# A change to a kernel

A Trainium2 kernel in Tile. Each change is traced through the code before it is run; then its result is given, and at the end why.

## The inputs

From the reference program:

~~~python
D_MODEL = 1024
BATCH = 1
SEQ = 128
DEPTH = 2
DEC_BATCH = 1
DEC_SEQ = 512
PAST_LEN = 128
GRID_W = 64
EPS = 1e-6
MLA_HEADS = 8
MLA_NOPE = 64
MLA_ROPE = 32
MLA_QK = MLA_NOPE + MLA_ROPE
MLA_V = 64
MLA_Q_RANK = 384
MLA_KV_RANK = 256
MLA_WIDTH = MLA_HEADS * MLA_V
ROPE_THETA = 10000.0
ATTN_BLOCK = 128
GDN_HEADS = 4
GDN_DK = 128
GDN_DV = 128
GDN_KW = GDN_HEADS * GDN_DK
GDN_VW = GDN_HEADS * GDN_DV
GDN_CHUNK = 64
CONV_W = 5
CM_GROUPS = 4
CM_CHUNK = 128
CM_WIDTH = 512
CM_GW = CM_WIDTH // CM_GROUPS
N_BRANCH = 3
BRANCH_W = 512
SPLIT_SIZES = (MLA_Q_RANK, MLA_KV_RANK, MLA_ROPE, MLA_WIDTH,
               2 * GDN_KW + GDN_VW, 2 * GDN_HEADS, 2 * GDN_HEADS, GDN_VW,
               CM_WIDTH, CM_WIDTH, CM_WIDTH, N_BRANCH * D_MODEL)
D_IN = sum(SPLIT_SIZES)
kernel_name = "hybrid_mla_gdn_chunkmlp_prefix_diffusion_step"
~~~

The reference program's inputs, by name, type and shape:

~~~text
x_prompt: float32 [1, 128, 1024]
x_sample: float32 [1, 512, 1024]
cache_ckv: float32 [1, 2, 128, 256]
cache_krope: float32 [1, 2, 128, 32]
state_gdn: float32 [1, 2, 2, 4, 128, 128]
c: float32 [1, 1024]
c_ctx: float32 [1024]
norm_g: float32 [2, 1024]
w_mod: float32 [2, 1024, 3072]
b_mod: float32 [2, 3072]
w_in: float32 [2, 1024, 7856]
q_a_norm: float32 [2, 384]
w_uq: float32 [2, 384, 768]
kv_a_norm: float32 [2, 256]
w_ukv: float32 [2, 256, 1024]
q_norm: float32 [2, 96]
k_norm: float32 [2, 96]
conv_w: float32 [2, 5, 1536]
a_log: float32 [2, 2, 4]
dt_bias: float32 [2, 2, 4]
gdn_onorm: float32 [2, 128]
cm_ln_g: float32 [2, 512]
cm_ln_b: float32 [2, 512]
w_s: float32 [2, 4, 128, 128]
b_s: float32 [2, 4, 128]
w_branch: float32 [2, 3, 512, 1024]
w_o: float32 [2, 1024, 1024]
~~~

## The kernel

This version passes the check below. Parts that the changes do not touch are left out, as marked.

~~~python
from contextlib import ExitStack
import concourse.bass as bass
import concourse.tile as tile
from concourse import mybir
from concourse._compat import with_exitstack
F32 = mybir.dt.float32
F32R = mybir.dt.float32r
I32 = mybir.dt.int32
AF = mybir.ActivationFunctionType
ALU = mybir.AluOpType
AX = mybir.AxisListType
PSUM = bass.MemoryType.PSUM
P = 128
NT = 640
NL = 512
HF = 320
KM = 8
DEPTH = 2
NB = {"G": 13, "V": 3, "qkv": 8, "C": 5, "D": 6, "ld": 1, "th": 3, "iv": 8, "Q": 8, "R": 12, "raw": 3, "hi": 3, "lo": 3}
EPS = 1e-6
HP = 100000
QK_SCALE = 96.0 ** -0.5
GELU_C = 0.7978845608028654
GELU_A = 0.044715
B_CQ, B_CKV, B_ZA, B_QKV, B_ZB, B_CU, B_CV, B_ZC, B_GL = 0, 3, 5, 9, 21, 25, 29, 33, 37
BLOCK_COLS = (
# ... lines 27 to 30 left out
    + [2736 + 128 * j for j in range(4)]
    + [3248 + 128 * j for j in range(4)]
    + [3760 + 128 * j for j in range(4)]
    + [4272 + 128 * j for j in range(4)]
    + [4784 + 128 * j for j in range(24)]
)
class Kern:
    pass
@with_exitstack
def trunk_kernel(ctx: ExitStack, tc: tile.TileContext, a, o, depth=DEPTH, dump=None):
    nc = tc.nc
    V, S, G, PE = nc.vector, nc.scalar, nc.gpsimd, nc.tensor
    const = ctx.enter_context(tc.tile_pool(name="const", bufs=1))
    lay = ctx.enter_context(tc.tile_pool(name="lay", bufs=2))
    sb = ctx.enter_context(tc.tile_pool(name="sb", bufs=2))
    ps = ctx.enter_context(tc.tile_pool(name="ps", bufs=2, space=PSUM))
    uid = [0]
    def T(shape, tag, dt=F32, bufs=None, pool=None):
        uid[0] += 1
        kw = {} if bufs is None else {"bufs": bufs}
        return (pool or sb).tile(shape, dt, tag=tag, name=f"{tag}_{uid[0]}", **kw)
    def pdense():
        return T([P, 512], "dn", pool=ps, bufs=2)
    def p1():
        return T([P, 512], "mm", pool=ps, bufs=2)
    def p2():
        return T([P, 1024], "p2", pool=ps, bufs=2)
    def X(tag, shape, dt=F32):
        return T(shape, tag, dt, bufs=NB[tag])
    def rsqrt(v, y, w):
        V.tensor_scalar(w.bitcast(I32), v.bitcast(I32), 1, None, ALU.logical_shift_right)
        V.tensor_scalar(y.bitcast(I32), w.bitcast(I32), -1.0, float(0x5F3759DF), ALU.mult, ALU.add)
        for _ in range(3):
            V.tensor_tensor(w, v, y, ALU.mult)
            V.scalar_tensor_tensor(w, w, -0.5, y, ALU.mult, ALU.mult)
            V.scalar_tensor_tensor(y, w, 1.5, y, ALU.add, ALU.mult)
        return y
    def R(shape):
        return X("R", shape)
    def dbg(name, t):
        if dump and name in dump:
            nc.sync.dma_start(dump[name], t)
    def cload(name, shape):
        t = T(shape, "c_" + name, pool=const)
        nc.sync.dma_start(t, a[name])
        return t
    cc = cload("cc", [P, KM, 2])
    ident = cload("ident", [P, P])
    dram = ctx.enter_context(tc.tile_pool(name="dram", bufs=1, space=bass.MemoryType.DRAM))
    xt = [None] * KM
    xsrc = [a["xT"][:, k, :] for k in range(KM)]
    masks = T([P, 2, P], "c_masks", pool=const)
    LE, GE = range(2)
    ones = T([P, P], "c_ones", pool=const)
    V.memset(ones, 1.0)
    strict = T([P, 2, P], "c_strict", F32R, pool=const)
    m01 = T([P, 2], "c_m01", pool=const)
    halves = T([P, 2], "c_halves", pool=const)
    i16 = T([P, 16], "c_i16", pool=const)
    msk16 = T([P, 32], "c_msk16", pool=const)
    cos = T([P, 6, 32], "c_cos", pool=const)
    sin = T([P, 6, 32], "c_sin", pool=const)
    ropeT = T([P, NT], "c_ropeT", pool=const)
    s32 = T([P, KM, 32], "c_s32", pool=const)
    V.memset(s32, 0.0)
    cth = T([P, KM, 2], "c_cth", pool=const)
    S.activation(cth, cc, AF.Tanh, scale=0.5)
    V.scalar_tensor_tensor(cth, cth, 1.0, cc, ALU.add, ALU.mult)
    V.tensor_scalar(s32[:, :, 0:2], cth, 0.5, None, ALU.mult)
    def wload(src):
        w = X("raw", [P, 512])
        nc.sync.dma_start(w[:, 0 : src.shape[1]], src)
        return w
    def split_w(w, hi, lo):
        S.copy(hi, w)
        V.tensor_tensor(lo, w, hi, ALU.subtract)
    def wsplit(src, m=P):
        n = src.shape[1]
        w, hi, lo = wload(src), X("hi", [P, 512], F32R), X("lo", [P, 512], F32R)
        with tc.high_priority(HP):
            split_w(w[:, 0:n], hi[:, 0:n], lo[:, 0:n])
        return [(hi[:, c : c + m], lo[:, c : c + m]) for c in range(0, n, m)]
    def mm3(out, ah, al, bh, bl, start, stop):
        PE.matmul(out, ah, bh, start=start, stop=False)
        PE.matmul(out, ah, bl, start=False, stop=False)
        PE.matmul(out, al, bh, start=False, stop=stop)
    def dense(wk, xh, xl, evac, m=P):
        for hf in range(2):
            acc = pdense()
            cs = slice(hf * HF, hf * HF + HF)
            for k, (wh, wl) in enumerate(wk):
                mm3(acc[0:m, 0:HF], wh, wl, xh[k][:, cs], xl[k][:, cs], k == 0, k == len(wk) - 1)
            with tc.high_priority(HP):
                evac(acc[0:m, 0:HF], hf * HF, hf * HF + HF)
    def dense_side(blocks):
        acc = []
        for n in range(len(blocks)):
            if n == 0:
                acc.append((pdense(), pdense()))
            else:
                p_ = p2()
                acc.append((p_[:, 0:512], p_[:, 512:1024]))
        def run(xh, xl):
            for k in range(KM):
                for (wk, m, evac), ac in zip(blocks, acc):
                    for hf in range(2):
                        cs = slice(hf * HF, hf * HF + HF)
                        mm3(ac[hf][0:m, 0:HF], wk[k][0], wk[k][1], xh[k][:, cs], xl[k][:, cs], k == 0, k == KM - 1)
            for (wk, m, evac), ac in zip(blocks, acc):
                with tc.high_priority(HP):
                    for hf in range(2):
                        evac(ac[hf][0:m, 0:HF], hf * HF, hf * HF + HF)
        return run
    class Mod:
        def __init__(self, l):
            self.l = l
            self.bm = T([P, 24], "bmod", pool=lay)
            nc.sync.dma_start(self.bm, a["b_mod"][l])
            self.ng = T([P, KM], "normg", pool=lay)
            nc.sync.dma_start(self.ng, a["norm_g"][l])
            self.raw = T([P, 24, 2], "mod", pool=lay)
            self.sc = T([P, KM, 2], "scale", pool=lay)
            self.gate = T([P, KM, 2], "gate", pool=lay)
        def groups(self, gs, psum=p2):
            acc = psum()
            for k in range(KM):
                if k and k % 2 == 0:
                    yield
                for i, g in enumerate(gs):
                    w = X("G", [P, 512])
                    nc.sync.dma_start(w, a["w_mod"][self.l, g, k])
                    for h in range(2):
                        q = 2 * i + h
                        PE.matmul(acc[32 * q : 32 * q + 32, 0:256], s32[:, k, :], w[:, 256 * h : 256 * h + 256], start=(k == 0), stop=(k == KM - 1), tile_position=(0, 32 * q))
            rows = T([P, 256], "mrow", bufs=1)
            V.tensor_copy(rows, acc[:, 0:256])
            pm = p1()
            for b in range(2):
                PE.transpose(pm[:, b * P : (b + 1) * P], rows[:, b * P : (b + 1) * P], ident)
            for i, g in enumerate(gs):
                tiles = slice(4 * g, 4 * g + 4)
                m = self.raw[:, tiles, :]
                bc = lambda v: v.unsqueeze(2).broadcast_to([P, 4, 2])
                bm = bc(self.bm[:, tiles]).rearrange("p (h b) c -> p h b c", b=2)
                src = pm[:, 0:256].rearrange("p (b i h c) -> p i h b c", b=2, i=2, h=2)[:, i, :, :, 0:2]
                V.tensor_tensor(m.rearrange("p (h b) c -> p h b c", b=2), src, bm, ALU.add)
                ks = slice(4 * (g % 2), 4 * (g % 2) + 4)
                if g // 2 == 1:
                    V.scalar_tensor_tensor(self.sc[:, ks, :], m, 1.0, bc(self.ng[:, ks]), ALU.add, ALU.mult)
                if g // 2 == 2:
                    V.tensor_scalar(self.gate[:, ks, :], m, 0.25, None, ALU.mult)
            yield
    STREAMS = ((0, NL, 0), (NL, NT, 1))
    def norm_add(k):
        if k == 0:
            nsum[0] = X("C", [P, NT])
        sq = nsum[0] if k == 0 else X("C", [P, NT])
        S.activation(sq, xt[k], AF.Square)
        if 0 < k < KM - 1:
            V.tensor_tensor(nsum[0], nsum[0], sq, ALU.add)
        return sq
    def norm_end(sq):
        pn = p2()
        for n, s_ in enumerate((nsum[0], sq)):
# ... lines 195 to 208 left out
    def make_h(rs, md, k):
        n = X("qkv", [P, NT])
        hi = T([P, NT], f"hh{k}", F32R, bufs=1)
        lo = T([P, NT], f"hl{k}", F32R, bufs=1)
        for c0, c1, s in STREAMS:
            cs, shift = slice(c0, c1), md.raw[:, k, s : s + 1]
            V.scalar_tensor_tensor(n[:, cs], xt[k][:, cs], md.sc[:, k, s : s + 1], rs[:, cs], ALU.mult, ALU.mult)
            S.activation(hi[:, cs], n[:, cs], AF.Identity, bias=shift)
            V.scalar_tensor_tensor(lo[:, cs], n[:, cs], shift, hi[:, cs], ALU.add, ALU.subtract)
        return hi, lo
    def tanh2(psrc, tag="th"):
        t = X("th", [P, HF])
        S.activation(t, psrc, AF.Tanh, scale=0.5)
        return t
    def split2(f):
        hi = X("qkv", [P, NT], F32R)
        S.copy(hi, f)
        lo = X("qkv", [P, NT], F32R)
        V.tensor_tensor(lo, f, hi, ALU.subtract)
        return hi, lo
    def spill(t):
        uid[0] += 1
        d_ = dram.tile([P, NT], F32, tag=f"sp{uid[0]}", name=f"sp{uid[0]}")
        nc.sync.dma_start(d_, t)
        return d_
    mods = []
    nsum = [None]
    def first_weights(l):
        return wsplit(a["w_small"][l], 48), wsplit(a["w_in"][l, B_QKV, 0]) + wsplit(a["w_in"][l, B_QKV, 1])
    def layer(l, md, hh, hl, fill, early):
        K = Kern()
        def lvec(name, shape, src=None):
            t = T(shape, "l_" + name, pool=lay)
            nc.sync.dma_start(t, a[name][l] if src is None else src)
            return t
        def win(b, evac):
            dense(wsplit(a["w_in"][l, b, 0]) + wsplit(a["w_in"][l, b, 1]), hh, hl, evac)
        convw = lvec("conv_w", [P, 12, 5])
        onorm = lvec("gdn_onorm", [P, 1])
        def conv_buf():
            buf = X("C", [P, NT + 8])
            G.memset(buf[:, 0:2], 0.0)
            G.memset(buf[:, 514:518], 0.0)
            G.memset(buf[:, 646:648], 0.0)
            def evac(acc, c0, c1):
                if c0 == 0:
                    S.copy(buf[:, 2:322], acc)
                else:
                    S.copy(buf[:, 322:514], acc[:, 0:192])
                    S.copy(buf[:, 518:646], acc[:, 192:320])
            return buf, evac
        def conv_silu(j, buf, outs):
            cv = X("C", [P, 644])
            S.activation(cv, buf[:, 0:644], AF.Copy, scale=convw[:, j, 0:1])
            for w in range(1, 5):
                V.scalar_tensor_tensor(cv, buf[:, w : w + 644], convw[:, j, w : w + 1], cv, ALU.mult, ALU.add)
            th = X("C", [P, 644])
            S.activation(th, cv, AF.Tanh, scale=0.5)
            V.scalar_tensor_tensor(outs[0], th[:, 0:512], 1.0, cv[:, 0:512], ALU.add, ALU.mult)
            V.scalar_tensor_tensor(outs[1], th[:, 516:644], 1.0, cv[:, 516:644], ALU.add, ALU.mult)
        smallT = X("C", [48, NT])
        begun, ev_q = conv_buf()
        ws, wq = early or first_weights(l)
        dense_side([(ws, 48, lambda acc, c0, c1: V.tensor_copy(smallT[:, c0:c1], acc)), (wq, P, ev_q)])(hh, hl)
        if l == 0:
            late_constants()
        pt = p1()
        for t in range(5):
            PE.transpose(pt[:, 48 * t : 48 * t + 48], smallT[:, t * P : (t + 1) * P], ident[0:48, 0:48])
        tok = T([P, 5, 48], "tok", bufs=1)
        V.tensor_copy(tok, pt[:, 0:240].rearrange("p (a b) -> p a b", b=48))
        nc.sync.dma_start(o["new_krope"][l], tok[:, 4, 0:32])
        alog = lvec("a_log", [P, 8], a["a_log"][l].partition_broadcast(P))
        dtb = lvec("dt_bias", [P, 8], a["dt_bias"][l].partition_broadcast(P))
        nea = T([P, 8], "nea", bufs=1)
        S.activation(nea, alog, AF.Exp)
        V.tensor_scalar(nea, nea, -1.0, None, ALU.mult)
        bc58 = lambda v: v.unsqueeze(1).broadcast_to([P, 5, 8])
        xa = T([P, 5, 8], "g_xa", bufs=1)
        V.tensor_tensor(xa, tok[:, :, 32:40], bc58(dtb), ALU.add)
        ya = T([P, 5, 8], "g_ya", bufs=1)
        S.activation(ya, xa, AF.Abs)
        S.activation(ya, ya, AF.Exp, scale=-1.0)
# ... lines 292 to 297 left out
        acc = T([P, 5, 8], "g_acc", bufs=1)
# ... lines 299 to 322 left out
        E = T([P, 5, 5, 8], "g_E", bufs=1)
# ... lines 324 to 329 left out
        def qkv_head(h, begun=()):
            out = []
            for n, j in enumerate((h, 4 + h, 8 + h)):
                t = X("qkv", [P, 5, P])
                if n < len(begun):
                    buf = begun[n]
                else:
                    buf, evac = conv_buf()
                    win(B_QKV + j, evac)
                conv_silu(j, buf, (t[:, 0:4, :], t[:, 4, :]))
                out.append(t)
            return out
        def gdn_head(h, qT, kT, vT):
# ... lines 343 to 395 left out
            Y = inverse(Bc, br2)
# ... lines 397 to 400 left out
                dbg(f"Yb{l}", Y[1])
            vn = [X("V", [P, 5, P]), X("V", [P, 5, P])]
            z = X("V", [P, 5, P])
            st = []
            for d in range(2):
                s0 = T([P, P], "Q", bufs=NB["Q"])
                nc.sync.dma_start(s0, a["state"][l, d, h])
                st.append(s0)
            zdone = [0] * 5
            def vnew(d, t, rp):
                pvn = p1()
                PE.matmul(pvn[:, 0:P], Y[d][:, t, :], rp, start=True, stop=True)
                vs = None
                if t != (3, 0)[d]:
                    vs = X("Q", [P, P])
                    S.activation(vs, pvn[:, 0:P], AF.Copy, scale=res[:, d, t : t + 1])
                S.activation(vn[d][:, t, :], pvn[:, 0:P], AF.Copy, scale=br2[:, d, t : t + 1])
                return vs
            def att_out(t, acc_z):
                po = p1()
                PE.matmul(po[:, 0:P], at[0][:, t, :], vn[0][:, t, :], start=True, stop=False)
                PE.matmul(po[:, 0:P], at[1][:, t, :], vn[1][:, t, :], start=False, stop=True)
                if acc_z:
                    V.tensor_tensor(z[:, t, :], po[:, 0:P], z[:, t, :], ALU.add)
                else:
                    V.tensor_copy(z[:, t, :], po[:, 0:P])
            for d in range(2):
                vs = vnew(d, 4, vt[:, 4, :])
                pc = p1()
                PE.matmul(pc[:, 0:P], kt_[:, 4, :], vs, start=True, stop=True)
                sc_ = T([P, P], "Q", bufs=NB["Q"])
                S.copy(sc_, pc[:, 0:P])
                nc.sync.dma_start(o["new_state"][l, d, h], sc_)
            att_out(4, False)
            for step in range(4):
                for d in range(2):
                    t = step if d == 0 else 3 - step
                    col = 4 * d + h
                    pks = p1()
                    PE.matmul(pks[:, 0:P], kT[:, t, :], st[d], start=True, stop=True)
                    PE.matmul(pks[:, P : 2 * P], qT[:, t, :], st[d], start=True, stop=True)
                    rp = T([P, P], "Q", bufs=NB["Q"])
                    V.scalar_tensor_tensor(rp, pks[:, 0:P], nE[:, d, t, col : col + 1], vt[:, t, :], ALU.mult, ALU.add)
# ... lines 444 to 480 left out
        def inverse(B, br2):
# ... lines 482 to 492 left out
            MIR = [16 * (j // 16) + 15 - j % 16 for j in range(32)]
# ... lines 494 to 509 left out
            LT = X("iv", [P, 5, 32])
# ... lines 511 to 535 left out
            Y = [X("G", [P, 5, P]), X("G", [P, 5, P])]
            for d in range(2):
                G.memset(Y[d], 0.0)
            YT = X("iv", [P, 5, 64])
# ... lines 540 to 593 left out
        def silu_block(b, tag):
            zt = X(tag, [P, NT])
            def evac(acc, c0, c1):
                th = tanh2(acc)
                V.scalar_tensor_tensor(zt[:, c0:c1], th, 1.0, acc, ALU.add, ALU.mult)
            win(b, evac)
            return zt
        def gelu_block(b, tag):
            gt_ = T([P, NT], tag, bufs=1)
            def evac(acc, c0, c1):
                q_ = X("th", [P, HF])
                S.activation(q_, acc, AF.Square)
                V.scalar_tensor_tensor(q_, q_, 1.0 / GELU_A, acc, ALU.add, ALU.mult)
                S.activation(q_, q_, AF.Tanh, scale=GELU_C * GELU_A)
                V.scalar_tensor_tensor(gt_[:, c0:c1], q_, 1.0, acc, ALU.add, ALU.mult)
            win(b, evac)
            return gt_
        heads = [qkv_head(0, [begun]), qkv_head(1)]
        gd = [gdn_head(0, *heads[0])]
        next(gd[0])
        gd.append(gdn_head(1, *heads[1]))
        next(gd[1])
        next(gd[0])
        next(gd[0], None)
        gv = [gelu_block(B_CV + q, f"ya{q}") for q in range(4)]
        heads.append(qkv_head(2))
        gd.append(gdn_head(2, *heads[2]))
        next(gd[2])
        next(gd[1])
        next(gd[1], None)
        with tc.high_priority(HP):
            vnt = []
            mv = T([P, 5, 2], "mv", bufs=1)
            for t in range(5):
                pt = pdense()
                for q in range(4):
                    PE.transpose(pt[:, q * P : (q + 1) * P], gv[q][:, t * P : (t + 1) * P], ident)
# ... lines 631 to 634 left out
                S.copy(vx, pt)
                vnt.append(vx)
            lv = R([P, 5])
            V.tensor_scalar(lv, mv[:, :, 1], 4.0 * EPS, None, ALU.add)
# ... lines 639 to 641 left out
        cu = [gelu_block(B_CU + q, f"ya{4 + q}") for q in range(4)]
        heads.append(qkv_head(3))
        gd.append(gdn_head(3, *heads[3]))
        next(gd[3])
        next(gd[2])
        next(gd[2], None)
        brC = []
        wsT = X("C", [P, 4, P])
        nc.sync.dma_start(wsT, a["w_sT"][l])
        bsb = X("C", [P, 512])
        nc.sync.dma_start(bsb, a["b_s"][l].partition_broadcast(P))
        lng = lvec("cm_ln_g", [P, 4])
        lnb = lvec("cm_ln_b", [P, 4])
        prs = pdense()
        PE.matmul(prs, ones, wsT.rearrange("p a b -> p (a b)"), start=True, stop=True)
        b2 = X("C", [P, 4, P])
        for q in range(4):
            V.scalar_tensor_tensor(b2[:, q, :], prs[:, q * P : (q + 1) * P], lnb[:, q : q + 1], bsb[:, q * P : (q + 1) * P], ALU.mult, ALU.add)
        lngh = T([P, 4], "lngh", bufs=1)
        V.tensor_scalar(b2, b2, 0.5, None, ALU.mult)
# ... lines 662 to 678 left out
        left = [0]
        def mod_fill():
            if fill:
                next(fill[0])
                left[0] = (left[0] + 1) % 4
                if left[0] == 0:
                    fill.pop(0)
        def branch(n, brs):
            bh, bl = [], []
            for q, f in enumerate(brs):
                if n == 0:
                    mod_fill()
                if n < 2:
                    u = X("ld", [P, NT])
                    nc.sync.dma_start(u, f)
                    f = silu_block((B_ZA, B_ZB)[n] + q, "C")
                    V.tensor_tensor(f, f, u, ALU.mult)
                hi, lo = split2(f)
                bh.append(hi)
                bl.append(lo)
            for m in range(KM):
                if n == 0:
                    mod_fill()
                ga = {}
                def ev1(acc, c0, c1):
                    ga[c0] = X("th", [P, HF])
                    S.activation(ga[c0], acc, AF.Tanh, scale=0.5)
# ... lines 706 to 710 left out
                def ev2(acc, c0, c1):
                    if first:
                        V.scalar_tensor_tensor(y[:, c0:c1], ga[c0], 1.0, acc, ALU.add, ALU.mult)
                    else:
                        V.scalar_tensor_tensor(ga[c0], ga[c0], 1.0, acc, ALU.add, ALU.mult)
                        V.tensor_tensor(y[:, c0:c1], y[:, c0:c1], ga[c0], ALU.add)
# ... lines 717 to 741 left out
                def evac(acc, c0, c1):
                    S.activation(hi[:, c0:c1], acc, AF.Copy, scale=norm[:, j : j + 1])
                    V.scalar_tensor_tensor(lo[:, c0:c1], acc, norm[:, j : j + 1], hi[:, c0:c1], ALU.mult, ALU.subtract)
                    S.activation(sq[:, c0:c1], acc, AF.Square)
                    if tag == "ckv" and c0:
                        S.copy(ckvc[:, j, :], acc[:, 192:320])
# ... lines 748 to 770 left out
        V.tensor_scalar(rkv2, rkv2, 1.0 / 96, None, ALU.mult)
        pt = p1()
        cks = T([P, 2, P], "iv", bufs=NB["iv"])
        for j in range(2):
            V.tensor_scalar(cks[:, j, :], ckvc[:, j, :], kva[:, j : j + 1], None, ALU.mult)
            PE.transpose(pt[:, j * P : (j + 1) * P], cks[:, j, :], ident)
        nck = T([P, 256], "iv", bufs=NB["iv"])
        V.tensor_scalar(nck, pt[:, 0:256], rkv[:, 4:5], None, ALU.mult)
        nc.sync.dma_start(o["new_ckv"][l], nck)
        cch = T([P, 2, P], "iv", bufs=NB["iv"])
        nc.sync.dma_start(cch, a["cache_ckvT"][l])
        cchh = T([P, 2, P], "iv", F32R, bufs=NB["iv"])
        cchl = T([P, 2, P], "iv", F32R, bufs=NB["iv"])
        for j in range(2):
            S.copy(cchh[:, j, :], cch[:, j, :])
            V.tensor_tensor(cchl[:, j, :], cch[:, j, :], cchh[:, j, :], ALU.subtract)
        krt = T([P, 6, 32], "krt", bufs=1)
        V.tensor_copy(krt[:, 0:5, :], tok[:, :, 0:32])
        nc.sync.dma_start(krt[:, 5, :], a["cache_krope"][l])
        ksq = T([P, 6, 32], "ksq", bufs=1)
        V.tensor_tensor(ksq, krt, krt, ALU.mult)
        ssr = T([P, 6], "ssr", bufs=1)
        V.tensor_reduce(ssr, ksq, AX.X, ALU.add)
        V.tensor_scalar(ssr, ssr, 1.0 / 96, EPS, ALU.mult, ALU.add)
        krot = T([P, 6, 32], "krot", bufs=1)
        kv4 = krt.rearrange("p t (a b c) -> p (t a) b c", a=2, b=2)
        ko4 = ksq.rearrange("p t (a b c) -> p (t a) b c", a=2, b=2)
        V.tensor_tensor(krot, krt, kcos, ALU.mult)
        s4 = ksin.rearrange("p t (a b c) -> p (t a) b c", a=2, b=2)
        V.tensor_tensor(ko4[:, :, 0, :], kv4[:, :, 1, :], s4[:, :, 0, :], ALU.mult)
        V.tensor_tensor(ko4[:, :, 1, :], kv4[:, :, 0, :], s4[:, :, 1, :], ALU.mult)
        V.tensor_tensor(krot, krot, ksq, ALU.add)
        brA = []
        def awsplit(src, n):
            w, hi, lo = X("G", [P, 576]), X("G", [P, 576], F32R), X("G", [P, 576], F32R)
            nc.sync.dma_start(w[:, 0:n], src)
            split_w(w[:, 0:n], hi[:, 0:n], lo[:, 0:n])
            return hi, lo
        class Pair:
            pass
        h2 = lambda p_: p_.rearrange("p (a b) -> p a b", b=512)[:, :, 0:HF]
        n2 = lambda t_: t_.rearrange("p (a b) -> p a b", b=HF)
        def prep(hp, pr):
            pr.qT = []
            ss = R([P, 2, 5])
            sq = [X("G", [P, NT]), X("G", [P, NT])]
            for j in range(2):
                wuh, wul = awsplit(a["w_uq"][l, 2 * hp + j], 384)
                pq = p2()
                for hf in range(2):
# ... lines 821 to 884 left out
            for j in range(2):
# ... lines 886 to 892 left out
                kT = X("G", [P, NT])
                S.copy(kT, ptk[:, 0:640])
                S.copy(pr.kTc[:, j, :], ptk[:, 640:768])
                pr.kT.append(kT)
            yield
        def softmax(src, n, pr, j, t, out):
            with tc.high_priority(HP):
                mx = T([P, 1], "mx1", bufs=3)
                V.tensor_reduce(mx, src, AX.X, ALU.max)
                sc_ = pr.scl[:, j, t : t + 1]
                V.scalar_tensor_tensor(mx, mx, -1.0, sc_, ALU.mult, ALU.mult)
                ls = T([P, 1], "ls1", bufs=3)
                S.activation(out, src, AF.Exp, scale=sc_, bias=mx[:, 0:1], accum_out=ls[:, 0:1])
                V.reciprocal(ls, ls)
                V.tensor_scalar(out, out, ls[:, 0:1], None, ALU.mult)
        def latent_tile(pr, qt):
            qs = slice(qt * P, (qt + 1) * P)
            PT = []
# ... lines 911 to 947 left out
        for _ in prep(0, pairs[0]):
            pass
        for hp in range(4):
# ... lines 951 to 963 left out
        for k in range(KM):
# ... lines 965 to 967 left out
            V.tensor_tensor(lo_, yacc[k], hi_, ALU.subtract)
            yh.append(hi_)
            yl.append(lo_)
        last = l == depth - 1
        for m in range(KM):
            wk = wsplit(a["w_o"][l, m, 0]) + wsplit(a["w_o"][l, m, 1])
            xo = X("ld", [P, NT])
            nc.sync.dma_start(xo, xsrc[m])
            xn = T([P, NT], f"ya{m}", bufs=1)
            def evac(acc, c0, c1):
                cuts = ((0, c1, 0),) if c0 == 0 else ((c0, NL, 0), (NL, c1, 1))
                for b0, b1, s in cuts:
                    V.scalar_tensor_tensor(xn[:, b0:b1], acc[:, b0 - c0 : b1 - c0], md.gate[:, m, s : s + 1], xo[:, b0:b1], ALU.mult, ALU.add)
            dense(wk, yh, yl, evac)
            if last:
                nc.sync.dma_start(o["y"][:, m, :], xn)
            else:
                xt[m] = xn
                xsrc[m] = spill(xn)
                sq = norm_add(m)
        return None if last else sq
    for k in range(KM):
        xt[k] = T([P, NT], f"ya{k}", bufs=1)
        nc.sync.dma_start(xt[k], a["xT"][:, k, :])
    mods.append(Mod(0))
    def mod_groups(l, gs):
        yield from mods[l].groups(gs)
    def late_constants():
        for name, t in (("masks", masks), ("m01", m01), ("halves", halves), ("i16", i16), ("msk16", msk16), ("cos", cos), ("sin", sin), ("ropeT", ropeT)):
            nc.sync.dma_start(t, a[name])
        sload = X("G", [P, 2, P])
        nc.sync.dma_start(sload, a["strict"])
        S.copy(strict, sload)
        mods.extend(Mod(l) for l in range(1, depth))
    for k in range(KM):
        sq = norm_add(k)
    hs = []
    for half in range(2):
        if half:
            early = first_weights(0)
        for n, _ in enumerate(mods[0].groups((half, 2 + half))):
            if half == 0 and n == 1:
                rs = norm_end(sq)
        hs += [make_h(rs, mods[0], k) for k in range(4 * half, 4 * half + 4)]
    for l in range(depth):
        fill = [] if l else [mod_groups(0, (4, 5))]
        if l + 1 < depth:
            fill += [mod_groups(l + 1, (g, 2 + g)) for g in range(2)]
        sq = layer(l, mods[l], [h[0] for h in hs], [h[1] for h in hs], fill, early if l == 0 else None)
        if l + 1 < depth:
            rs = norm_end(sq)
            for _ in mods[l + 1].groups((4, 5), p1):
                pass
            hs = [make_h(rs, mods[l + 1], k) for k in range(KM)]
def shape_constants(np):
    p = np.arange(128)
    f = lambda x: np.ascontiguousarray(x, dtype=np.float32)
    le = p[:, None] <= p[None, :]
    masks = np.stack([le, le.T], 1)
    strict = np.stack([p[:, None] > p[None, :], p[:, None] < p[None, :]], 1)
    low = (p % 32) < 16
    m01 = np.stack([low, ~low], 1)
    i16 = (p[:, None] % 16) == np.arange(16)[None, :]
    c32 = np.arange(32)
    msk16 = low[:, None] ^ (c32 < 16)[None, :]
    inv = np.float32(10000.0) ** (-np.arange(8, dtype=np.float32) / np.float32(8))
    tok = np.arange(512)
    ang = np.stack([(tok // 64).astype(np.float32)[:, None] * inv, (tok % 64).astype(np.float32)[:, None] * inv], 1)
    cs, sn = np.cos(ang), np.sin(ang)
    cos = np.stack([cs, cs], 2).reshape(4, 128, 32)
    sin = np.stack([-sn, sn], 2).reshape(4, 128, 32)
    ropeT = np.concatenate([np.ones((64, 640))] + [np.concatenate([t.reshape(512, 32).T, np.full((32, 128), v)], 1) for t, v in ((cos, 1.0), (sin, 0.0))], 0)
    cos = np.concatenate([cos, np.ones((2, 128, 32))], 0).transpose(1, 0, 2)
    sin = np.concatenate([sin, np.zeros((2, 128, 32))], 0).transpose(1, 0, 2)
    return {"ident": f(np.eye(128)), "masks": f(masks), "strict": f(strict), "m01": f(m01), "halves": f((p[:, None] < 64) == np.array([True, False])), "i16": f(i16), "msk16": f(msk16),
            "cos": f(cos), "sin": f(sin), "ropeT": f(ropeT)}
def lay_out(np, x):
    f = np.ascontiguousarray
    L = DEPTH
    A = {k: np.asarray(v) for k, v in x.items()}
# ... lines 1048 to 1082 left out
OUTS = {"y": (128, 8, 640), "new_ckv": (2, 128, 256), "new_krope": (2, 128, 32), "new_state": (2, 2, 4, 128, 128)}
def kernel(**inputs):
# ... lines 1085 to 1089 left out
    a = {k: nc.dram_tensor(f"in_{k}", v.shape, mybir.dt.from_np(v.dtype), kind="ExternalInput").ap() for k, v in arrays.items()}
    o = {k: nc.dram_tensor(f"out_{k}", s, F32, kind="ExternalOutput").ap() for k, s in OUTS.items()}
# ... lines 1092 to 1103 left out
~~~

## The check

Each version is built for the chip and then run in the instruction-level simulator with its race detector on. The run must end, and the outputs must be finite and agree with the reference within bounds. A version can fail by a data race, a semaphore race, a deadlock, NaN or inf, wrong values, a read of memory that it has not written, or a refusal by the build. The simulator fills memory that was never written with NaN and refuses most reads of bytes that still belong to an earlier tile. Tile gives a tile its slot at its first write; tiles of one tag take their slots in the order in which the code first writes them, while other ready work may be reordered; a deadlock over slots is found when the kernel is built.

## Change 1, to the kernel above

~~~diff
--- before.py
+++ after.py
@@ -34,12 +34,293 @@
     + [4272 + 128 * j for j in range(4)]
     + [4784 + 128 * j for j in range(24)]
 )
+ENG = {"V": "vector", "S": "scalar", "G": "gpsimd", "PE": "tensor", "SP": "sync"}
+TAIL = {"V": 80, "S": 95, "G": 60}
+HOP = {"V": 60, "S": 60, "G": 100, "PE": 60, "SP": 60}
+SLACK = 150
+ISSUE = 55
+DMA_LAG, DMA_RATE = 1900, 250.0
+class Op:
+    __slots__ = ("n", "eng", "meth", "args", "kw", "prio", "preds", "succs", "tiles", "ready", "occ", "lat", "end", "left", "ins", "ld")
+class Recorder:
+    def __init__(self, tc):
+        self.tc, self.ops, self.off = tc, [], 0
+        self.acc = {}
+        self.tag = {}
+        self.users = {}
+        self.boxes = {}
+        self.rows = {}
+    def engine(self, e):
+        return RecEngine(self, e)
+    def hp(self):
+        return RecHigh(self)
+    def tile(self, t, tag, psum, shape, bufs):
+        nm = t.tensor.name
+        self.tag[nm] = (tag, psum, bufs)
+        row = 1
+        for n in shape[1:]:
+            row *= n
+        self.rows[nm] = row
+        return t
+    def box(self, ap):
+        t = ap.tensor
+        key = (t.name, ap.offset, str(ap.ap))
+        b = self.boxes.get(key)
+        if b is None:
+            dims = [tuple(x) for x in ap.ap]
+            (ps, pc), free = dims[0], dims[1:]
+            row = self.rows[t.name]
+            p0, o = divmod(ap.offset, row)
+            offs = [o]
+            for st, ct in free:
+                if ct > 1 and st:
+                    offs = [x + st * i for x in offs for i in range(ct)]
+            m = 0
+            if self.tag[t.name][1]:
+                for x in {x // 512 for x in offs}:
+                    m |= 1 << x
+                b = (0, P, m)
+            else:
+                for x in offs:
+                    m |= 1 << x
+                b = (p0, p0 + (pc if ps else 1), m)
+            self.boxes[key] = b
+        return b
+    def add(self, eng, meth, args, kw):
+        op = Op()
+        op.n, op.eng, op.meth, op.args, op.kw = len(self.ops), eng, meth, args, kw
+        op.prio = op.n - self.off
+        op.preds, op.succs, op.tiles = set(), [], []
+        outs, ins = [], []
+        for i, x in enumerate(args):
+            if isinstance(x, bass.AP):
+                (outs if i == 0 else ins).append(x)
+        for k, x in kw.items():
+            if isinstance(x, bass.AP):
+                (outs if k == "accum_out" else ins).append(x)
+        for w, aps in ((False, ins), (True, outs)):
+            for ap in aps:
+                nm = ap.tensor.name
+                if nm not in self.tag:
+                    continue
+                p0, p1, m = self.box(ap)
+                lst = self.acc.setdefault(nm, [])
+                keep = []
+                for a_ in lst:
+                    q, qw, q0, q1, qm = a_
+                    hit = (w or qw) and q0 < p1 and p0 < q1 and (m & qm)
+                    if hit and q is not op:
+                        op.preds.add(q.n)
+                    if not (w and p0 <= q0 and q1 <= p1 and (qm & ~m) == 0 and q is not op and q.eng != "SP"):
+                        keep.append(a_)
+                keep.append((op, w, p0, p1, m))
+                self.acc[nm] = keep
+                u = self.users.setdefault(nm, [])
+                if not u or u[-1] is not op:
+                    u.append(op)
+                if nm not in op.tiles:
+                    op.tiles.append(nm)
+        self.cost(op, outs, ins)
+        self.ops.append(op)
+    def cost(self, op, outs, ins):
+        size = lambda x: x.free_size() if callable(x.free_size) else x.free_size
+        e = op.eng
+        op.ld = 0
+        if e == "SP":
+            big = max((x.nbytes() if callable(x.nbytes) else x.nbytes) for x in outs + ins)
+            op.occ, op.lat = ISSUE, big / DMA_RATE
+        elif e == "PE":
+            n = size(outs[0])
+            if op.meth == "transpose":
+                op.ld, op.occ = 107, max(n / 2.4, 64) + 2
+            elif ins[0].dtype == F32R:
+                op.ld, op.occ = 107, n / 2.4 + 13
+            else:
+                rows = ins[0].ap[0][1]
+                op.ld, op.occ = (107, 4 * n / 2.4 + 4) if rows > 64 else (40, 4 * n / 2.4 + 4)
+                if rows > 64:
+                    op.occ = max(op.occ, 120)
+            op.lat = op.occ + 180
+        else:
+            n = max(size(x) for x in outs[:1] + ins[:1])
+            ps = any(self.tag.get(x.tensor.name, ("", False, 0))[1] for x in outs + ins)
+            if e == "V":
+                quick = op.meth in ("tensor_scalar", "tensor_copy", "memset") and not ps
+                d = max(160, 150 + (0.63 if quick else 1.05 * (1 if not ps else 1.0)) * n)
+                if op.meth == "reciprocal":
+                    d = max(160, 150 + 2 * n)
+            elif e == "S":
+                d = max(230, 165 + 0.88 * n) + (190 if "accum_out" in op.kw else 0)
+            else:
+                d = 200 + 1.2 * n
+            op.occ, op.lat = d - TAIL[e], d
+    def plan(self):
+        import heapq
+        ops = self.ops
+        for op in ops:
+            for p in op.preds:
+                ops[p].succs.append(op)
+            op.left, op.ready, op.end = len(op.preds), 0.0, None
+        order, free, nxt, last = {}, {}, {}, {}
+        for nm, u in self.users.items():
+            tag, psum, bufs = self.tag[nm]
+            op0 = u[0]
+            order.setdefault(tag, []).append((op0.n, nm))
+            free.setdefault(tag, [(0.0, None)] * bufs)
+            last[nm] = len(u)
+        pos = {}
+        for tag, l in order.items():
+            l.sort()
+            nxt[tag] = 0
+            for i, (_, nm) in enumerate(l):
+                pos[nm] = i
+        home = set()
+        avail = {e: [] for e in ENG}
+        blocked = {}
+        busy = {e: 0.0 for e in ENG}
+        ev = []
+        seq = [0]
+        def post(t, kind, x):
+            seq[0] += 1
+            heapq.heappush(ev, (t, seq[0], kind, x))
+        pe = {"ld": 0.0, "mm": 0.0, "prev": 0.0}
+        dma_free = [0.0]
+        out = []
+        self.slotdeps = []
+        self.reads = {}
+        def slots_ok(op, t):
+            for nm in op.tiles:
+                if nm in home:
+                    continue
+                tag = self.tag[nm][0]
+                if nxt[tag] != pos[nm] or not any(f[0] <= t for f in free[tag]):
+                    return tag
+            return None
+        def finish(op, start, t):
+            out.append(op)
+            for nm in op.tiles:
+                if nm in home:
+                    continue
+                home.add(nm)
+                tag = self.tag[nm][0]
+                fl = free[tag]
+                i = min((i for i in range(len(fl)) if fl[i][0] <= t), key=lambda i: fl[i][0])
+                f = fl.pop(i)
+                if f[1] is not None:
+                    self.slotdeps.append((op, f[1]))
+                nxt[tag] += 1
+                for b in blocked.pop(tag, ()):
+                    post(t, "rdy", b)
+            for nm in op.tiles:
+                last[nm] -= 1
+                if last[nm] == 0:
+                    tag = self.tag[nm][0]
+                    te = max(x.end for x in self.users[nm]) + 60
+                    free[tag].append((te, nm))
+                    post(te, "slot", tag)
+            for s_ in op.succs:
+                s_.left -= 1
+                lag = 0.0
+                if s_.eng != op.eng or op.eng == "SP":
+                    lag = HOP[s_.eng] + (SLACK if s_.eng == "PE" else 0)
+                elif op.eng == "PE":
+                    lag = -1e6
+                s_.ready = max(s_.ready, op.end + lag)
+                if s_.left == 0:
+                    post(s_.ready, "rdy", s_)
+        def dispatch(e, t):
+            h = avail[e]
+            if busy[e] > t:
+                return
+            while h:
+                _, _, op = heapq.heappop(h)
+                tag = slots_ok(op, t)
+                if tag is not None:
+                    blocked.setdefault(tag, []).append(op)
+                    continue
+                if e == "PE":
+                    ld0 = max(pe["ld"], pe["prev"], t if op.ready > pe["prev"] else 0.0)
+                    ld1 = ld0 + op.ld
+                    mm0 = max(ld1, pe["mm"])
+                    pe["ld"], pe["prev"], pe["mm"] = ld1, mm0, mm0 + op.occ
+                    op.end = mm0 + op.lat
+                    busy[e] = mm0
+                elif e == "SP":
+                    s0 = max(t, dma_free[0])
+                    dma_free[0] = s0 + op.lat
+                    op.end = max(s0 + op.lat, t) + DMA_LAG
+                    busy[e] = t + op.occ
+                else:
+                    op.end = t + op.lat
+                    busy[e] = t + op.occ
+                finish(op, t, t)
+                post(busy[e], "eng", e)
+                return
+        for op in ops:
+            if op.left == 0:
+                post(0.0, "rdy", op)
+        while ev:
+            t = ev[0][0]
+            touched = set()
+            while ev and ev[0][0] <= t:
+                _, _, kind, x = heapq.heappop(ev)
+                if kind == "rdy":
+                    heapq.heappush(avail[x.eng], (x.prio, x.n, x))
+                    touched.add(x.eng)
+                elif kind == "eng":
+                    touched.add(x)
+                else:
+                    for b in blocked.pop(x, ()):
+                        heapq.heappush(avail[b.eng], (b.prio, b.n, b))
+                        touched.add(b.eng)
+            for e in touched:
+                dispatch(e, t)
+        assert len(out) == len(ops), (len(out), len(ops), {k: len(v) for k, v in blocked.items()})
+        self.total = max(op.end for op in out)
+        return out
+    def issue(self):
+        out = self.plan()
+        self.rank = {op.n: i for i, op in enumerate(out)}
+        nc = self.tc.nc
+        deps = {}
+        for op, nm in self.slotdeps:
+            deps.setdefault(op.n, []).append(nm)
+        prev = {}
+        def behind(op, other, why):
+            info = mybir.DependencyInfo(mybir.DependencyClass.NoSync, mybir.DependencyReason.DATA)
+            self.tc.add_manual_dep(op.ins.ins, other.ins.ins.name, info, reason=why)
+        for op in out:
+            op.ins = getattr(getattr(nc, ENG[op.eng]), op.meth)(*op.args, **op.kw)
+            if op.eng in prev:
+                behind(op, prev[op.eng], "order")
+            prev[op.eng] = op
+            for nm in deps.get(op.n, ()):
+                lastof = {}
+                for u in self.users[nm]:
+                    if u.eng not in lastof or self.rank[u.n] > self.rank[lastof[u.eng].n]:
+                        lastof[u.eng] = u
+                for u in lastof.values():
+                    if u.eng != op.eng:
+                        behind(op, u, "slot")
+class RecEngine:
+    def __init__(self, rec, e):
+        self.rec, self.e = rec, e
+    def __getattr__(self, meth):
+        return lambda *args, **kw: self.rec.add(self.e, meth, args, kw)
+class RecHigh:
+    def __init__(self, rec):
+        self.rec = rec
+    def __enter__(self):
+        self.rec.off += HP
+    def __exit__(self, *x):
+        self.rec.off -= HP
 class Kern:
     pass
 @with_exitstack
 def trunk_kernel(ctx: ExitStack, tc: tile.TileContext, a, o, depth=DEPTH, dump=None):
     nc = tc.nc
-    V, S, G, PE = nc.vector, nc.scalar, nc.gpsimd, nc.tensor
+    rec = Recorder(tc)
+    V, S, G, PE, SY = (rec.engine(e) for e in ("V", "S", "G", "PE", "SP"))
     const = ctx.enter_context(tc.tile_pool(name="const", bufs=1))
     lay = ctx.enter_context(tc.tile_pool(name="lay", bufs=2))
     sb = ctx.enter_context(tc.tile_pool(name="sb", bufs=2))
@@ -48,7 +329,8 @@
     def T(shape, tag, dt=F32, bufs=None, pool=None):
         uid[0] += 1
         kw = {} if bufs is None else {"bufs": bufs}
-        return (pool or sb).tile(shape, dt, tag=tag, name=f"{tag}_{uid[0]}", **kw)
+        t = (pool or sb).tile(shape, dt, tag=tag, name=f"{tag}_{uid[0]}", **kw)
+        return rec.tile(t, tag, pool is ps, shape, bufs or (2 if pool is lay or pool is None else 1))
     def pdense():
         return T([P, 512], "dn", pool=ps, bufs=2)
     def p1():
@@ -69,10 +351,10 @@
         return X("R", shape)
     def dbg(name, t):
         if dump and name in dump:
-            nc.sync.dma_start(dump[name], t)
+            SY.dma_start(dump[name], t)
     def cload(name, shape):
         t = T(shape, "c_" + name, pool=const)
-        nc.sync.dma_start(t, a[name])
+        SY.dma_start(t, a[name])
         return t
     cc = cload("cc", [P, KM, 2])
     ident = cload("ident", [P, P])
@@ -99,7 +381,7 @@
     V.tensor_scalar(s32[:, :, 0:2], cth, 0.5, None, ALU.mult)
     def wload(src):
         w = X("raw", [P, 512])
-        nc.sync.dma_start(w[:, 0 : src.shape[1]], src)
+        SY.dma_start(w[:, 0 : src.shape[1]], src)
         return w
     def split_w(w, hi, lo):
         S.copy(hi, w)
@@ -107,7 +389,7 @@
     def wsplit(src, m=P):
         n = src.shape[1]
         w, hi, lo = wload(src), X("hi", [P, 512], F32R), X("lo", [P, 512], F32R)
-        with tc.high_priority(HP):
+        with rec.hp():
             split_w(w[:, 0:n], hi[:, 0:n], lo[:, 0:n])
         return [(hi[:, c : c + m], lo[:, c : c + m]) for c in range(0, n, m)]
     def mm3(out, ah, al, bh, bl, start, stop):
@@ -120,7 +402,7 @@
             cs = slice(hf * HF, hf * HF + HF)
             for k, (wh, wl) in enumerate(wk):
                 mm3(acc[0:m, 0:HF], wh, wl, xh[k][:, cs], xl[k][:, cs], k == 0, k == len(wk) - 1)
-            with tc.high_priority(HP):
+            with rec.hp():
                 evac(acc[0:m, 0:HF], hf * HF, hf * HF + HF)
     def dense_side(blocks):
         acc = []
@@ -137,7 +419,7 @@
                         cs = slice(hf * HF, hf * HF + HF)
                         mm3(ac[hf][0:m, 0:HF], wk[k][0], wk[k][1], xh[k][:, cs], xl[k][:, cs], k == 0, k == KM - 1)
             for (wk, m, evac), ac in zip(blocks, acc):
-                with tc.high_priority(HP):
+                with rec.hp():
                     for hf in range(2):
                         evac(ac[hf][0:m, 0:HF], hf * HF, hf * HF + HF)
         return run
@@ -145,9 +427,9 @@
         def __init__(self, l):
             self.l = l
             self.bm = T([P, 24], "bmod", pool=lay)
-            nc.sync.dma_start(self.bm, a["b_mod"][l])
+            SY.dma_start(self.bm, a["b_mod"][l])
             self.ng = T([P, KM], "normg", pool=lay)
-            nc.sync.dma_start(self.ng, a["norm_g"][l])
+            SY.dma_start(self.ng, a["norm_g"][l])
             self.raw = T([P, 24, 2], "mod", pool=lay)
             self.sc = T([P, KM, 2], "scale", pool=lay)
             self.gate = T([P, KM, 2], "gate", pool=lay)
@@ -158,7 +440,7 @@
                     yield
                 for i, g in enumerate(gs):
                     w = X("G", [P, 512])
-                    nc.sync.dma_start(w, a["w_mod"][self.l, g, k])
+                    SY.dma_start(w, a["w_mod"][self.l, g, k])
                     for h in range(2):
                         q = 2 * i + h
                         PE.matmul(acc[32 * q : 32 * q + 32, 0:256], s32[:, k, :], w[:, 256 * h : 256 * h + 256], start=(k == 0), stop=(k == KM - 1), tile_position=(0, 32 * q))
@@ -229,7 +511,8 @@
     def spill(t):
         uid[0] += 1
         d_ = dram.tile([P, NT], F32, tag=f"sp{uid[0]}", name=f"sp{uid[0]}")
-        nc.sync.dma_start(d_, t)
+        rec.tile(d_, f"sp{uid[0]}", False, [P, NT], 1)
+        SY.dma_start(d_, t)
         return d_
     mods = []
     nsum = [None]
@@ -239,7 +522,7 @@
         K = Kern()
         def lvec(name, shape, src=None):
             t = T(shape, "l_" + name, pool=lay)
-            nc.sync.dma_start(t, a[name][l] if src is None else src)
+            SY.dma_start(t, a[name][l] if src is None else src)
             return t
         def win(b, evac):
             dense(wsplit(a["w_in"][l, b, 0]) + wsplit(a["w_in"][l, b, 1]), hh, hl, evac)
@@ -277,7 +560,7 @@
             PE.transpose(pt[:, 48 * t : 48 * t + 48], smallT[:, t * P : (t + 1) * P], ident[0:48, 0:48])
         tok = T([P, 5, 48], "tok", bufs=1)
         V.tensor_copy(tok, pt[:, 0:240].rearrange("p (a b) -> p a b", b=48))
-        nc.sync.dma_start(o["new_krope"][l], tok[:, 4, 0:32])
+        SY.dma_start(o["new_krope"][l], tok[:, 4, 0:32])
         alog = lvec("a_log", [P, 8], a["a_log"][l].partition_broadcast(P))
         dtb = lvec("dt_bias", [P, 8], a["dt_bias"][l].partition_broadcast(P))
         nea = T([P, 8], "nea", bufs=1)
@@ -404,7 +687,7 @@
             st = []
             for d in range(2):
                 s0 = T([P, P], "Q", bufs=NB["Q"])
-                nc.sync.dma_start(s0, a["state"][l, d, h])
+                SY.dma_start(s0, a["state"][l, d, h])
                 st.append(s0)
             zdone = [0] * 5
             def vnew(d, t, rp):
@@ -430,7 +713,7 @@
                 PE.matmul(pc[:, 0:P], kt_[:, 4, :], vs, start=True, stop=True)
                 sc_ = T([P, P], "Q", bufs=NB["Q"])
                 S.copy(sc_, pc[:, 0:P])
-                nc.sync.dma_start(o["new_state"][l, d, h], sc_)
+                SY.dma_start(o["new_state"][l, d, h], sc_)
             att_out(4, False)
             for step in range(4):
                 for d in range(2):
@@ -621,7 +904,7 @@
         next(gd[2])
         next(gd[1])
         next(gd[1], None)
-        with tc.high_priority(HP):
+        with rec.hp():
             vnt = []
             mv = T([P, 5, 2], "mv", bufs=1)
             for t in range(5):
@@ -647,9 +930,9 @@
         next(gd[2], None)
         brC = []
         wsT = X("C", [P, 4, P])
-        nc.sync.dma_start(wsT, a["w_sT"][l])
+        SY.dma_start(wsT, a["w_sT"][l])
         bsb = X("C", [P, 512])
-        nc.sync.dma_start(bsb, a["b_s"][l].partition_broadcast(P))
+        SY.dma_start(bsb, a["b_s"][l].partition_broadcast(P))
         lng = lvec("cm_ln_g", [P, 4])
         lnb = lvec("cm_ln_b", [P, 4])
         prs = pdense()
@@ -690,7 +973,7 @@
                     mod_fill()
                 if n < 2:
                     u = X("ld", [P, NT])
-                    nc.sync.dma_start(u, f)
+                    SY.dma_start(u, f)
                     f = silu_block((B_ZA, B_ZB)[n] + q, "C")
                     V.tensor_tensor(f, f, u, ALU.mult)
                 hi, lo = split2(f)
@@ -776,9 +1059,9 @@
             PE.transpose(pt[:, j * P : (j + 1) * P], cks[:, j, :], ident)
         nck = T([P, 256], "iv", bufs=NB["iv"])
         V.tensor_scalar(nck, pt[:, 0:256], rkv[:, 4:5], None, ALU.mult)
-        nc.sync.dma_start(o["new_ckv"][l], nck)
+        SY.dma_start(o["new_ckv"][l], nck)
         cch = T([P, 2, P], "iv", bufs=NB["iv"])
-        nc.sync.dma_start(cch, a["cache_ckvT"][l])
+        SY.dma_start(cch, a["cache_ckvT"][l])
         cchh = T([P, 2, P], "iv", F32R, bufs=NB["iv"])
         cchl = T([P, 2, P], "iv", F32R, bufs=NB["iv"])
         for j in range(2):
@@ -786,7 +1069,7 @@
             V.tensor_tensor(cchl[:, j, :], cch[:, j, :], cchh[:, j, :], ALU.subtract)
         krt = T([P, 6, 32], "krt", bufs=1)
         V.tensor_copy(krt[:, 0:5, :], tok[:, :, 0:32])
-        nc.sync.dma_start(krt[:, 5, :], a["cache_krope"][l])
+        SY.dma_start(krt[:, 5, :], a["cache_krope"][l])
         ksq = T([P, 6, 32], "ksq", bufs=1)
         V.tensor_tensor(ksq, krt, krt, ALU.mult)
         ssr = T([P, 6], "ssr", bufs=1)
@@ -803,7 +1086,7 @@
         brA = []
         def awsplit(src, n):
             w, hi, lo = X("G", [P, 576]), X("G", [P, 576], F32R), X("G", [P, 576], F32R)
-            nc.sync.dma_start(w[:, 0:n], src)
+            SY.dma_start(w[:, 0:n], src)
             split_w(w[:, 0:n], hi[:, 0:n], lo[:, 0:n])
             return hi, lo
         class Pair:
@@ -896,7 +1179,7 @@
                 pr.kT.append(kT)
             yield
         def softmax(src, n, pr, j, t, out):
-            with tc.high_priority(HP):
+            with rec.hp():
                 mx = T([P, 1], "mx1", bufs=3)
                 V.tensor_reduce(mx, src, AX.X, ALU.max)
                 sc_ = pr.scl[:, j, t : t + 1]
@@ -972,7 +1255,7 @@
         for m in range(KM):
             wk = wsplit(a["w_o"][l, m, 0]) + wsplit(a["w_o"][l, m, 1])
             xo = X("ld", [P, NT])
-            nc.sync.dma_start(xo, xsrc[m])
+            SY.dma_start(xo, xsrc[m])
             xn = T([P, NT], f"ya{m}", bufs=1)
             def evac(acc, c0, c1):
                 cuts = ((0, c1, 0),) if c0 == 0 else ((c0, NL, 0), (NL, c1, 1))
@@ -980,7 +1263,7 @@
                     V.scalar_tensor_tensor(xn[:, b0:b1], acc[:, b0 - c0 : b1 - c0], md.gate[:, m, s : s + 1], xo[:, b0:b1], ALU.mult, ALU.add)
             dense(wk, yh, yl, evac)
             if last:
-                nc.sync.dma_start(o["y"][:, m, :], xn)
+                SY.dma_start(o["y"][:, m, :], xn)
             else:
                 xt[m] = xn
                 xsrc[m] = spill(xn)
@@ -988,15 +1271,15 @@
         return None if last else sq
     for k in range(KM):
         xt[k] = T([P, NT], f"ya{k}", bufs=1)
-        nc.sync.dma_start(xt[k], a["xT"][:, k, :])
+        SY.dma_start(xt[k], a["xT"][:, k, :])
     mods.append(Mod(0))
     def mod_groups(l, gs):
         yield from mods[l].groups(gs)
     def late_constants():
         for name, t in (("masks", masks), ("m01", m01), ("halves", halves), ("i16", i16), ("msk16", msk16), ("cos", cos), ("sin", sin), ("ropeT", ropeT)):
-            nc.sync.dma_start(t, a[name])
+            SY.dma_start(t, a[name])
         sload = X("G", [P, 2, P])
-        nc.sync.dma_start(sload, a["strict"])
+        SY.dma_start(sload, a["strict"])
         S.copy(strict, sload)
         mods.extend(Mod(l) for l in range(1, depth))
     for k in range(KM):
@@ -1019,6 +1302,7 @@
             for _ in mods[l + 1].groups((4, 5), p1):
                 pass
             hs = [make_h(rs, mods[l + 1], k) for k in range(KM)]
+    rec.issue()
 def shape_constants(np):
     p = np.arange(128)
     f = lambda x: np.ascontiguousarray(x, dtype=np.float32)
~~~

### Trace

1. Hunks in order.
 - New constants plus `Op`, `Recorder`, `RecEngine` and `RecHigh`: host code that stores calls, derives predecessors, plans an order, then emits.
 - `trunk_kernel` head: V, S, G, PE and the new SY become recorders.
 - `T` registers each tile's tag, PSUM flag, row length and slot count.
 - `dbg`, `cload`, `wload`, `Mod`, `spill`, `lvec` and all later loads and stores: `nc.sync` becomes `SY`. `spill` also registers its DRAM tile.
 - `tc.high_priority(HP)` becomes `rec.hp()` in `wsplit`, `dense`, `dense_side`, the vnt block and `softmax`.
 - `rec.issue()` is added at the end. No shape, NB value, bank count or operand changes.

2. Are the pools still open at emission? `rec.issue()` is the last statement inside `trunk_kernel`, and the pools were entered on `ctx`, which closes afterwards. Tiles are created at recording, but slots come at first write, so early `tile()` calls hold nothing. Space is unchanged.

3. Does a delayed call see the right operands? `add` stores the AP objects in `args` and `kw`. Evac closures such as `V.tensor_copy(smallT[:, c0:c1], acc)` run at recording time, with the current `c0`, `ga` and `xn`. Rebinding `xt[m] = xn` later changes a list, not a stored AP. This closes.

4. Are outputs recognised? Argument 0 and `accum_out` are writes, everything else is a read.
 - `PE.matmul(out, ...)`, `S.activation(out, src, ..., accum_out=ls[:, 0:1])`, `SY.dma_start(dst, src)` and `V.tensor_reduce(mx, src, ...)` fit.
 - Keyword `scale=sc_` and `bias=mx[:, 0:1]` are APs counted as reads.
 - An accumulating matmul also reads its output, but a later write is ordered behind all earlier accesses, because `hit` needs only `w or qw`.

5. Are boxes exact?
 - For `rows[nm]=640` and `xt[k][:, 320:640]`, offset 320 gives p0=0, o=320 and bits 320..639.
 - `buf[:, 514:518]` in a 648-column row gives bits 514..517. The evac's 518:646 is disjoint, and the conv read 0:644 meets the memsets and both copies.
 - The partition slice `acc[32*q:32*q+32]` in PSUM becomes all 128 partitions and bit x//512, so ordering is by whole bank.
 - Broadcast step 0 adds no offsets, which is right.
 - `w.bitcast(I32)` keeps the 4-byte element size; the lookup relies on the AP's tensor name surviving the bitcast, and no printed line renames it.

6. Does pruning lose an order? An old entry goes only when a write covers its partitions and mask, and that same write has already added it through `op.preds.add(q.n)`. Later accesses of those bytes hit the write, so order is transitive. Entries from SP are retained. In-place `V.tensor_scalar(nea, nea, ...)` records its own read first, and `q is not op` prevents a self-edge.

7. Can reordering break PSUM accumulation? The Trainium skill's PSUM page says a `first_mm` matmul clears the written-bits of the bank on the quadrants it writes. In `pks`, two single-matmul groups sit in one bank at 0:P and P:2P. Both have mask 1, so they stay in recorded order and the first is complete. `Mod.groups` interleaves four quadrants of one bank in recorded order, as before. In `dense_side`, the two halves are columns 0:512 and 512:1024, thus bits 1 and 2, separate banks. No write moves inside a bank.

8. Are slot counts registered correctly? `bufs or (2 if pool is lay or pool is None else 1)`: G gets 13, "mx1" 3, `lay` 2, `const` 1, a default `sb` tile 2, PSUM an explicit 2, and the DRAM tile an explicit 1. These match the pools. Printed tags do not repeat across pools.

9. Does emission order agree with slot order? `pos` follows the first user's recorded number, and `slots_ok` demands `nxt[tag] == pos[nm]`. For "dn", positions 0 and 1 take both slots. Position 2 waits until `last[nm]` reaches 0 for one of them, meaning every user is already in `out`. A middle trip, G position 13, likewise needs one of 0..12 finished. The last tile has the same rule. So the emitted list is itself a legal serial execution.

10. Can the added edges make a cycle? Engine edges go to `prev[op.eng]`, already emitted. Slot edges go to users of a freed tile, also already in `out`, so `other.ins` exists. All edges point backward in `out`. If the scheduler runs one engine ahead, the earliest unfinished op in `out` still finds its older tiles released and no later tile of that tag placed. That closes a slot deadlock.

11. Does NoSync drop a needed wait? The Trainium skill's Vector page says a same-engine read after write is not safe without a wait. The real RAW, WAR and WAW edges are still made by Tile when the call is emitted, since its tracking follows emission order, which steps 4 to 6 show preserves data order. The manual edge adds scheduling order only. Whether a NoSync edge between a pair already joined by a data edge could weaken it is builder behaviour; no printed line indicates it does.

12. Can `plan` itself stop at its assertion? Slots of a tag are taken in fixed order, so with correct wake-ups it finishes whenever the recorded program can.
 - On the PE, `busy[e] = mm0` may lie before `t` when an op waited only for a slot, so an event can be posted in the past.
 - A second PE op needing another tag could then see `f[0] <= t` false after that tag's slot event was consumed.
 - It is rewoken by `blocked.pop(tag)` on the next placement in that tag, or by the next slot release. Being lost would need both PSUM slots free, no further activity in that tag, and that exact window. Most following PE ops belong to the tile just placed (`if nm in home: continue`). This remains possible but narrow.

13. Legality of new operands: none are new. DMAs remain on SP, GpSimd still only writes SBUF (the printed `G.memset` calls), and matmuls are identical. `add_manual_dep` has an instruction, a name, a DependencyInfo and a reason.

14. Left out in whole or part: branch, context_tile, gdn_head, inverse, kernel, latent_tile, lay_out, layer, lowrank, norm_end and prep. A call there with an output in another position would escape step 4, which is not assumed.

15. Cross-layer reads: `spill` writes `d_` through SY and registers it with row 640. Layer 1's `SY.dma_start(xo, xsrc[m])` reads the same name and so has the write as predecessor; Tile adds the wait. `late_constants` writes masks before their recorded users, and those reads hit its entries.

16. Weighing: no certain fault was found. The riskiest new access is the reordered first write into a reused slot, closed by `nxt[tag] != pos[nm]` together with the release at `last[nm] == 0`. Residual risks are the planner's backward clock and how NoSync edges combine with real ones. The forecast is a pass.

Verdict before the run: it passes the check (chance of passing: 75 in 100).

### Result

The version passed the check. It also gave the right result on a Trainium2 chip.

## Why change 1 passed

A near version deadlocked:

~~~text
DeadlockException: Deadlock detected!
Tile C_195_263 (needed by I-4242, InstMemset from kernel.py::287) is waiting for a slot of tag 'C' of pool 'sb' (bufs=5); all of that tag's slots are held by C_116_184, C_147_215, C_159_227, C_171_239, C_183_251.
Tile krt_3136_3204 (needed by I-4296, InstDMACopy from kernel.py::287) is waiting for a slot of tag 'krt' of pool 'sb' (bufs=1); all of that tag's slots are held by krt_1064_1132.
If the tiles on a line above must be live at the same time, raise bufs= for their tag or give some of them another tag.
  line 1368, in kernel: with tile.TileContext(nc) as tc:
~~~

From that version to this one (the hunks that bear on the fault; 3 others are left out):

~~~diff
--- before.py
+++ after.py
@@ -162,10 +162,8 @@
                 ops[p].succs.append(op)
             op.left, op.ready, op.end = len(op.preds), 0.0, None
-            op.first = []
         order, free, nxt, last = {}, {}, {}, {}
         for nm, u in self.users.items():
             tag, psum, bufs = self.tag[nm]
             op0 = u[0]
-            op0.first.append(nm)
             order.setdefault(tag, []).append((op0.n, nm))
             free.setdefault(tag, [(0.0, None)] * bufs)
@@ -177,4 +175,5 @@
             for i, (_, nm) in enumerate(l):
                 pos[nm] = i
+        home = set()
         avail = {e: [] for e in ENG}
         blocked = {}
@@ -191,5 +190,7 @@
         self.reads = {}
         def slots_ok(op, t):
-            for nm in op.first:
+            for nm in op.tiles:
+                if nm in home:
+                    continue
                 tag = self.tag[nm][0]
                 if nxt[tag] != pos[nm] or not any(f[0] <= t for f in free[tag]):
@@ -198,5 +199,8 @@
         def finish(op, start, t):
             out.append(op)
-            for nm in op.first:
+            for nm in op.tiles:
+                if nm in home:
+                    continue
+                home.add(nm)
                 tag = self.tag[nm][0]
                 fl = free[tag]
@@ -282,9 +286,13 @@
         for op, nm in self.slotdeps:
             deps.setdefault(op.n, []).append(nm)
-        no_sync = mybir.DependencyInfo(mybir.DependencyClass.NoSync, mybir.DependencyReason.DATA)
-        with self.tc.manual_schedule():
-            for op in out:
-                op.ins = getattr(getattr(nc, ENG[op.eng]), op.meth)(*op.args, **op.kw)
+        prev = {}
+        def behind(op, other, why):
+            info = mybir.DependencyInfo(mybir.DependencyClass.NoSync, mybir.DependencyReason.DATA)
+            self.tc.add_manual_dep(op.ins.ins, other.ins.ins.name, info, reason=why)
         for op in out:
+            op.ins = getattr(getattr(nc, ENG[op.eng]), op.meth)(*op.args, **op.kw)
+            if op.eng in prev:
+                behind(op, prev[op.eng], "order")
+            prev[op.eng] = op
             for nm in deps.get(op.n, ()):
                 lastof = {}
@@ -294,5 +302,5 @@
                 for u in lastof.values():
                     if u.eng != op.eng:
-                        pass
+                        behind(op, u, "slot")
 class RecEngine:
     def __init__(self, rec, e):
~~~

The riskiest spot is a tile whose first emitted toucher is not its first recorded one. `krt` is recorded first by `V.tensor_copy(krt[:, 0:5, :], ...)`. The DMA into `krt[:, 5, :]` writes disjoint columns and reads an untracked input, so it has no predecessor. `conv_buf`'s second and third memsets are in the same position.

The near version tested slots only `for nm in op.first`, the first recorded user. Such a DMA or memset could therefore be emitted before its tile's turn. Tile then needs a slot at that early write. The instruction waits, and with emission under `manual_schedule()` what follows it on its queue waits too, likely including work that would free the slot. The message agrees: an `InstDMACopy` waits for `krt_3136_3204` while `krt_1064_1132` holds the only slot, and an `InstMemset` waits for `C_195_263` with all five C slots held. That the memset is the second or third of its buffer is likely; the message does not say.

Here `slots_ok` and `finish` walk `op.tiles` and skip only `if nm in home`, so whichever op touches a tile first must pass `nxt[tag] != pos[nm]` and find a slot that the plan has freed. The edges `behind(op, prev[op.eng], "order")` and `behind(op, u, "slot")` carry that plan into Tile. The deciding rule, a slot at first write, is a stated fact of the builder.

The trace in hindsight. The forecast was right. Steps 9 and 10 decided it. Step 9 rests on the `nxt`/`pos` test, which the near version also had, and step 10 on the added edges; the deciding point, that every first toucher is tested through `op.tiles` and `home`, appears only as an aside in step 12.

Step 5 is false: "the conv read 0:644 meets the memsets and both copies". The third memset, 646:648, lies outside 0:644; windows 3:647 and 4:648 meet it. The copies number three.

Step 7 is false for one block: "the two halves are columns 0:512 and 512:1024" holds for `wq`; block 0 uses two `pdense()` tiles. Its "bits 1 and 2" are mask values; by `x // 512` the bits are 0 and 1.

The pass settles the doubts of steps 11 and 12 for this program. Step 14 leaves the unseen call sites open; the simulator and chip results cover them.

To carry over. When a kernel records its instructions and re-emits them in a planned order, check that slot admission is tested for whichever instruction touches a tile first in the new order, especially disjoint DMA or memset writes with no predecessor, and that the emitted edges enforce that order.
